# A change to a kernel

A Trainium2 kernel in raw Bass. Each change is traced through the code before it is run; then its result is given, and at the end why.

## The inputs

From the reference program:

~~~python
D_MODEL = 1024
BATCH = 1
SEQ = 512
DEPTH = 2
DEC_BATCH = 8
DEC_SEQ = 4
PAST_LEN = 256
PAGE_SIZE = 128
N_EVEN = (DEPTH + 1) // 2
N_ODD = DEPTH // 2
RET_HEADS = 4
RET_DK = 128
RET_DV = 128
RET_CHUNK = 128
RET_THETA = 10000.0
SG_GROUPS = 4
SG_CH = 128
SG_CHUNK = 128
RET_W = RET_HEADS * RET_DK
SG_W = SG_GROUPS * SG_CH
EVEN_IN = 4 * RET_W + 2 * SG_W
EVEN_OUT = RET_HEADS * RET_DV + SG_W
NSA_HEADS = 16
NSA_KV = 4
HEAD_DIM = D_MODEL // NSA_HEADS
NSA_REP = NSA_HEADS // NSA_KV
NSA_Q_W = NSA_HEADS * HEAD_DIM
NSA_KV_W = 6 * NSA_KV * HEAD_DIM
ODD_IN = NSA_Q_W + NSA_KV_W + 3 * NSA_HEADS
CMP_LEN = 32
CMP_STRIDE = 16
SEL_BLK = 64
SEL_TOPK = 16
SEL_QBLK = 64
WINDOW = 512
WIN_BLK = 128
ROPE_DIM = HEAD_DIM // 4
ROPE_THETA = 500000.0
ATTN_SCALE = HEAD_DIM ** -0.5
D_FF = ((8 * D_MODEL // 3 + 127) // 128) * 128
CONV_W = 3
EPS = 1e-6
NEG = -1e30
FORCE = 1e9
kernel_name = 'retnet_gmlp_nsa_convffn_hybrid_step'
~~~

The reference program's inputs, by name, type and shape:

~~~text
x_prompt: float32 [1, 512, 1024]
x_sample: float32 [8, 4, 1024]
state_ret: float32 [1, 8, 4, 128, 128]
cache_cmp: float32 [1, 20, 128, 2, 4, 64]
cache_sel: float32 [1, 20, 128, 2, 4, 64]
state_win: float32 [1, 8, 256, 2, 4, 64]
state_ffn: float32 [2, 8, 2, 5632]
page_table: int32 [8, 2]
norm_mix_pre: float32 [2, 1024]
norm_mix_post: float32 [2, 1024]
norm_ffn_pre: float32 [2, 1024]
norm_ffn_post: float32 [2, 1024]
e_w_in: float32 [1, 1024, 3072]
e_w_out: float32 [1, 1024, 1024]
e_sg_ln_g: float32 [1, 512]
e_sg_ln_b: float32 [1, 512]
e_sg_w: float32 [1, 4, 128, 128]
e_sg_b: float32 [1, 4, 128]
o_w_in: float32 [1, 1024, 2608]
o_w_out: float32 [1, 1024, 1024]
o_pe_k: float32 [1, 32, 64]
o_pe_v: float32 [1, 32, 64]
o_phi_k: float32 [1, 32, 64, 64]
o_phi_v: float32 [1, 32, 64, 64]
f_w_in: float32 [2, 1024, 5632]
f_conv_w: float32 [2, 3, 5632]
f_conv_b: float32 [2, 5632]
f_w_out: float32 [2, 2816, 1024]
~~~

## The kernel

This version passes the check below. Parts that the changes do not touch are left out, as marked.

~~~python
from contextlib import ExitStack
import numpy as np
import concourse.bass as bass
from concourse import mybir
F32 = mybir.dt.float32
F32R = mybir.dt.float32r
ALU = mybir.AluOpType
ACT = mybir.ActivationFunctionType
AX_X = mybir.AxisListType.X
P = 128
D = 1024
DC = D // P
SEQ, DB, DS = 512, 8, 4
NS = DB * DS
T = NS + SEQ
TH = T // 2
TQ = T // 4
NT = 1 + SEQ // P
# ... lines 19 to 21 left out
G, R, HD = 4, 4, 64
PAST, PAGE = 256, 128
# ... lines 24 to 27 left out
NCS = (PAST + DS - 32) // 16 + 1
# ... lines 29 to 34 left out
UNIT = 2048
# ... lines 36 to 38 left out
def tile_start(t):
    return 0 if t == 0 else NS + P * (t - 1)
def shape_constants():
# ... lines 42 to 89 left out
    pj = np.zeros((P, 2, NCS))
# ... lines 91 to 95 left out
def unit_plan():
    units = []
    for n in (10, 11, 4, 5, 0, 1, 2, 3, 8, 9, 6, 7):
        units.append(("even_in", 0, n, 5 if n in (4, 5, 10, 11) else 2))
    units += [("even_out", 0, n, 2) for n in range(4)]
    def ffn(layer):
        for half in range(2):
            for i in range(FH):
                units.append(("ffn_in", layer, (half, i), 2))
# ... lines 105 to 111 stand in the diff
UNITS = unit_plan()
FIRST_CHUNK = [sum(u[3] for u in UNITS[:n]) for n in range(len(UNITS) + 1)]
E_IN, E_OUT, F0 = 0, 12, 16
FFN_UNITS = 2 * (FH + DC)
O_IN = F0 + FFN_UNITS
O_OUT = O_IN + 11
F1 = O_OUT + 4
class Order:
    def __init__(self, eng, chain):
        self.eng, self.chain, self.count, self.last = eng, chain, {}, None
    def __call__(self, ins, sem=None):
        sem = self.chain if sem is None else sem
        self.count[id(sem)] = self.count.get(id(sem), 0) + 1
        ins.then_inc(sem, 1)
        self.last = (sem, self.count[id(sem)])
    def wait(self):
        self.eng.wait_ge(*self.last)
def build_program(nc, a, o):
    with ExitStack() as ctx:
        sems = {}
        def sem(name):
            if name not in sems:
                sems[name] = ctx.enter_context(nc.semaphore(name))
            return sems[name]
        place = {"at": 16512}
        def sb(name, shape, dt=F32, at=None):
            size = int(np.prod(shape[1:])) * 4
            size = (size + 31) // 32 * 32
            off = place["at"] if at is None else at
            assert off + size <= nc.sbuf_usable_end, (name, off, size)
            t = nc.alloc_sbuf_tensor_at(name, shape, dt, offset=off)
            if at is None:
                place["at"] = off + size
            return t
        xT = sb("xT", [P, DC, T])
        hH, hL = sb("hH", [P, DC, T], F32R), sb("hL", [P, DC, T], F32R)
        raw = sb("raw", [P, 2, UNIT])
        wH, wL = sb("wH", [P, 2, UNIT], F32R), sb("wL", [P, 2, UNIT], F32R)
# ... lines 150 to 155 left out
        vcs = sb("vcs", [2 * NCS, DB, P])
# ... lines 157 to 190 left out
        lnt_at = place["at"]
        lnt, lng, lnb = sb("lnt", [P, 512]), sb("lng", [P, 512]), sb("lnb", [P, 512])
        tril = sb("tril", [P, P])
        lns = sb("lns", [P, 4, NT * 4])
        vB = sb("vB", [NS, DB, P])
        s0 = sb("s0", [P, DB, 2, P])
        end_even = place["at"]
        place["at"] = lnt_at
        kNs = sb("kNs", [NS, RH, P])
        place["at"] = sin_at
        qds, inner_s = sb("qds", [P, RH, NS]), sb("inner_s", [NS, RH, NS])
        hsqs = [swp, cosE]
        place["at"] = R0
        xin = sb("xin", [P, NT, D])
        gin = sb("gin", [8, D])
        place["at"] = R0 + (DC + 2) * T * 4
        phiK, phiV = sb("phiK", [P, CL, P]), sb("phiV", [P, CL, P])
        cT = sb("cT", [P, 2, 2 * DB + 1, PAST])
        pages = sb("pages", [P, 4, 512], at=top - 2 * FH * P * 4)
        pe_in = sb("pe_in", [CL, 2, P], at=top - 2 * FH * P * 4 + 8192)
        assert place["at"] <= top - 2 * FH * P * 4 - DB * 2 * NCS * 4
        place["at"] = R0
        qN, kvN, gN = sb("qN", [P, NT, D]), sb("kvN", [P, NT, 3 * 512]), sb("gN", [P, NT, 48])
        cosO, sinO, rt = sb("cosO", [P, NT, 8]), sb("sinO", [P, NT, 8]), sb("rt", [P, 4, NT * 32])
        kcP, vcP, vcPt = sb("kcP", [P, 2, NCP]), sb("vcP", [NCP, 2, P]), sb("vcPt", [P, 2, NCP])
# ... lines 216 to 221 stand in the diff
        causal = sb("causal_sb", [P, SEQ])
        cmask, cvalid = sb("cmask", [P, 4, NCP]), sb("cvalid", [P, 4, NCP])
        cs, cmx, cpT = sb("cs", [P, R, NCP]), sb("cmx", [P, R]), sb("cpT", [NCP, R, P])
        negmax, rsum, rscale = sb("negmax", [P, 2]), sb("rsum", [P, 2]), sb("rscale", [P, 2])
        crs = sb("crs", [P, 2, R])
        qS = sb("qS", [P, DB, 2, 2, 32])
        gS, mask_new, pair_of = sb("gS", [P, DB, 3]), sb("mask_new_sb", [P, DB, NS]), sb("pair_of_sb", [P, 2, NCS])
        mask_s = sb("mask_s", [P, 2, KW])
        rows0 = sb("rows0", [P, 2, 2, NPG, 512], at=R0)
        rows1 = sb("rows1", [P, 2, 2, NPG, 512], at=R0 + (NT * D + 1536) * 4)
        row_slot = [rows0[:, 0], rows0[:, 1], rows1[:, 0], rows1[:, 1]]
        place["at"] = O1
        kTs = sb("kTs", [P, 2, 2, 2, KW])
        sms, prs, pTs = sb("sms", [P, 2, 2, KW]), sb("prs", [P, 2, 2, KW]), sb("pTs", [P, 2, 3, P])
        css, csm, cpb = sb("css", [P, DB, NCS]), sb("csm", [P, DB]), sb("cpb", [P, DB, 2, NCS])
        cpTs = sb("cpTs", [2 * NCS, DB, P])
        nms, rss, rsc = sb("nms", [P, DB, 2]), sb("rss", [P, DB, 3]), sb("rsc", [P, DB, 3])
        yout = sb("yout", [P, NT, D], at=R0 + DC * T * 4 + 64)
        gemm = [ctx.enter_context(nc.psum_tensor(f"gemm{n}", [P, 2, 512], F32)) for n in range(2)]
        misc = ctx.enter_context(nc.psum_tensor("misc", [P, 4, 512], F32))
        b4, b5, b6, b7 = (misc[:, n, :] for n in range(4))
        scratch = nc.dram_tensor("gate_scratch", (NS, 16, 3), F32).ap()
        def halves(ap):
            return ap.rearrange("p (a b) -> p a b", a=2)
# ... lines 246 to 249 left out
        gemm_done = sem("gemm_done")
        evacuated = [sem("evacuated0"), sem("evacuated1")]
# ... lines 252 to 254 left out
        root_ready, rec_ready, rstd_ready = sem("root_ready"), sem("rec_ready"), sem("rstd_ready")
        x_ready, y_scaled = sem("x_ready"), sem("y_scaled")
# ... lines 257 to 267 stand in the diff
        swapped, roped = sem("swapped"), sem("roped")
        k_turned, k_ready, in_done, in_ready, qd_ready = sem("k_turned"), sem("k_ready"), sem("in_done"), sem("in_ready"), sem("qd_ready")
# ... lines 270 to 279 left out
        gated_ready, act_hi, act_ready = sem("gated_ready"), sem("act_hi"), sem("act_ready")
        tail_set, tail_turned, tail_ev, rows_stored = sem("tail_set"), sem("tail_turned"), sem("tail_ev"), sem("rows_stored")
# ... lines 282 to 288 stand in the diff
        c_scored, c_sub, c_exped, c_ready, c_turned, c_ev = (sem("c_scored"), sem("c_sub"), sem("c_exped"), sem("c_ready"),
                                                             sem("c_turned"), sem("c_ev"))
        o_hi, o_lo = sem("o_hi"), sem("o_lo")
        rows_out_done, gates_out, gs_in, b_in = sem("rows_out_done"), sem("gates_out"), sem("gs_in"), sem("b_in")
# ... lines 293 to 299 left out
        out_turned, out_ev, out_stored = sem("out_turned"), sem("out_ev"), sem("out_stored")
        RS = misc[:, 1:3, 0:TH]
# ... lines 302 to 310 stand in the diff
        def heads_of(t, g):
            return qN[:, t, (g // 2) * 512:(g // 2) * 512 + 512].rearrange("p (r g d) -> p r g d", r=R, g=2)[:, :, g % 2, :]
        def sample_heads(z):
            j, g2, r2 = z // 4, (z // 2) % 2, z % 2
            c0 = 2 * (2 * j + g2)
            src = gemm[1][64 * g2:64 * g2 + 64, :, :].rearrange("p a (b j g r n) -> p (a b) j g r n", b=4, j=2, g=2, n=DS)
# ... lines 317 to 322 left out
        def unit_source(u):
# ... lines 324 to 328 left out
            elif kind == "odd_in":
# ... lines 330 to 371 left out
        def _(pe):
            order = Order(pe, pe_c)
            def turn(out, in_, sem_=None, k=P, base=0):
                ins = pe.transpose(out, in_, ident[base:base + k, base:base + k])
                if sem_ is not None:
                    order(ins, sem_)
                return ins
# ... lines 379 to 385 stand in the diff
                for n_k, k in enumerate(ks or range(nk)):
# ... lines 387 to 396 stand in the diff
                c = FIRST_CHUNK[u] + t
                take_slot(c)
                ts = tile_start(t)
                for k in range(DC):
                    if fill is not None:
                        pe.wait_ge(h_ready, DC * fill + k + 1)
                    wh, wl = wH[:, u % 2, k * 256:k * 256 + width], wL[:, u % 2, k * 256:k * 256 + width]
                    xh, xl = hH[:, k, ts:ts + P], hL[:, k, ts:ts + P]
                    for part, (x, w) in enumerate(((xh, wh), (xh, wl), (xl, wh))):
                        ins = pe.matmul(gemm[c % 2][:, 0, 0:width], x, w,
                                        start=(k == 0 and part == 0), stop=(k == DC - 1 and part == 2))
                order(ins, gemm_done)
            def unit(u):
                pe.wait_ge(lo_ready, u + 1)
            def square_sum(n, m, sq):
# ... lines 412 to 414 left out
                for q in range(4):
                    ins = pe.matmul(b4[32 * q:32 * q + 32, 0:TQ], mean_d[:, :], sq[m % 2][:, q * TQ:(q + 1) * TQ],
                                    start=(m == 0), stop=(m == DC - 1))
                order(ins, sq_used)
            def spread_rstd(n):
                pe.wait_ge(rec_ready, n + 1)
                for q in range(4):
                    ins = pe.matmul(misc[:, 1 + q // 2, (q % 2) * TQ:(q % 2 + 1) * TQ], spread[:, q, :], rr[:, :],
# ... lines 423 to 426 left out
            for dc in range(DC):
                if dc >= 2:
                    pe.wait_ge(xt_ready, dc - 1)
                for t in range(4):
                    turn(misc[:, dc % 2, t * P:(t + 1) * P], xin[:, t + 1, dc * P:(dc + 1) * P])
# ... lines 432 to 443 stand in the diff
                lo, hi = chunk_cols(c)
                pe.wait_ge(roped, 8)
                if c:
                    pe.wait_ge(s0_ready, c)
                for h in range(RH):
                    turn(b4[:, h * P:(h + 1) * P], kT[:, h, lo:hi], k_turned if h == RH - 1 else None)
                for h in range(RH):
                    ins = pe.matmul(b5[:, h * P:(h + 1) * P], kT[:, h, lo:hi], qT[:, h, lo:hi], start=True, stop=True)
                order(ins, in_done)
            def retention_values(c):
# ... lines 454 to 458 left out
                for h in range(RH):
                    ins = pe.matmul(b6[:, h * P:(h + 1) * P], vN[:, c + 1, h * P:(h + 1) * P], inner[:, h, :],
                                    start=True, stop=(c == 0))
                    if c:
                        ins = pe.matmul(b6[:, h * P:(h + 1) * P], st[:, h, :], qd[:, h, :], start=False, stop=True)
# ... lines 464 to 515 left out
            for n in range(12):
# ... lines 517 to 521 left out
                else:
                    for j in range(2):
                        feature_chunk(u, j, DC, hH, hL)
                        if n >= 8 and j == 0:
                            if n == 8:
                                pe.wait_ge(mix_ready, NT)
# ... lines 528 to 537 left out
            last = FIRST_CHUNK[E_OUT] - 1
            pe.wait_ge(evacuated[last % 2], last // 2 + 1)
            for h in range(RH):
                pe.wait_ge(hsq, h + 1)
                for n in range(2):
                    ins = pe.matmul(gemm[last % 2][32 * h:32 * h + 32, n, 0:TH], mean_k[:, :], hsqs[h % 2][:, n * TH:(n + 1) * TH],
# ... lines 544 to 548 left out
            for h in range(RH):
                if h:
                    pe.wait_ge(ret_ready, h)
# ... lines 552 to 558 stand in the diff
                    for z in range(2):
                        turn(b7[:, 32 * z:32 * z + CL], pe_in[:, z, :], pe_turned, k=CL)
                for n in (first, first + 1):
# ... lines 562 to 564 left out
                    for zj in range(4):
                        turn(misc[:, 1 + n % 2, zj * P:(zj + 1) * P], pages[:, n % 4, zj * P:(zj + 1) * P], page_turned if zj == 3 else None)
            def compress(z, l0, l1):
# ... lines 568 to 571 left out
                out = gemm[1][:, 0, 0:NBLK] if z else b7[:, 0:NBLK]
                for l in range(l0, l1):
                    ins = pe.matmul(out, (phiK, phiV)[z][:, l, :], cT[:, z, :, l:l + 16 * (NCS - 1) + 1:16],
                                    start=(l == 0), stop=(l == CL - 1))
                if l1 == CL:
                    order(ins, cmp_done)
            def project_out(first, fill, n):
                for i in range(4):
                    unit(first + i)
                    for j in range(2):
                        if fill and 2 * i + j:
# ... lines 583 to 605 left out
            def ffn(layer, fill, n):
                if layer == 0:
                    pe.wait_ge(cmp_ev, 1)
                    rows_in_turned(layer, 0, 4)
                    last = FIRST_CHUNK[F0] - 1
                    pe.wait_ge(evacuated[1], last // 2 + 1)
# ... lines 612 to 616 left out
                for half in range(2):
                    for i in range(FH):
# ... lines 619 to 621 left out
                        if i == 0 and half == 0:
                            pe.wait_ge(rows_ev, 3 * (layer + 1))
                            if layer == 0:
                                pe.wait_ge(cmp_ev, 2)
# ... lines 626 to 651 left out
            meet(pe, order, 2)
            def turn_rows():
                pe.wait_ge(o_ropes, 1)
                last = FIRST_CHUNK[O_IN + 2] - 1
                for c in (last - 1, last):
                    pe.wait_ge(evacuated[c % 2], c // 2 + 1)
                for z in range(4):
                    if z >= 2:
                        pe.wait_ge(cp_ev, z - 1)
                    for t in range(4):
                        turn(misc[:, z % 2, t * P:(t + 1) * P], kvN[:, t + 1, z * P:(z + 1) * P], cp_turned if t == 3 else None)
# ... lines 663 to 667 left out
                                    cPT[:, 2 * z:2 * z + 2, l:l + 16 * (NCP - 1) + 1:16], start=(l == 0), stop=(l == CL - 1))
                order(ins, cp_done)
# ... lines 670 to 677 stand in the diff
                    compress_prompt((n - 5) // 2)
                elif n == 8:
                    pe.wait_ge(cp_set, 2)
                    for j in range(2):
                        turn(b4[0:NCP, j * P:(j + 1) * P], vcPt[:, j, :], vp_turned if j else None)
            pe.wait_ge(o_ropes, 7)
            for z in range(8):
                turn(b6[:, z * NS:(z + 1) * NS], qN[0:NS, 0, z * P:(z + 1) * P], qs_turned if z == 7 else None, k=NS)
            meet(pe, order, 3)
            def scores(n):
                j, qt, g2, r, br = attention_unit(n)
                half = slice(64 * g2, 64 * g2 + 64)
                keys = (qt + 1) * P
                if n >= 2:
                    pe.wait_ge(masked, n - 1)
                if n % 8 == 0:
                    if n:
                        pe.wait_ge(c_sub, n // 8)
                    for rr_ in range(R):
                        ins = pe.matmul(b6[:, rr_ * NCP:(rr_ + 1) * NCP], qTj[half, rr_, qt * P:(qt + 1) * P], kcP[half, j, :], start=True, stop=True)
                    order(ins, c_scored)
                order(pe.matmul(gemm[0][:, n % 2, 0:keys], qTj[half, r, qt * P:(qt + 1) * P], (ksT, kwT)[br][half, j, 0:keys],
                                start=True, stop=True), s_done)
            def turn_probs(n):
# ... lines 702 to 705 left out
                for kt in range(qt + 1):
                    turn(gemm[1][:, n % 2, kt * P:(kt + 1) * P], pr[:, n % 2, kt * P:(kt + 1) * P], p_turned if kt == qt else None)
                if n % 8 == 0:
# ... lines 709 to 712 left out
                    for r in range(R):
                        turn(b7[0:NCP, r * P:(r + 1) * P], cs[:, r, :], c_turned if r == R - 1 else None)
            def mix_values(n):
# ... lines 716 to 718 left out
                if n % 8 == 0 and grp >= 2:
                    pe.wait_ge(o_lo, grp - 1)
# ... lines 721 to 751 left out
            def rows_turn(b):
                pe.wait_ge(row_in[b % 4], 48 * (b // 4 + 1))
                for br in range(2):
# ... lines 755 to 757 left out
                    for j in range(2):
                        for pg in range(NPG):
                            ins = turn(misc[:, br, (2 * j + pg) * P:(2 * j + pg + 1) * P], row_slot[b % 4][:, br, pg, j * P:(j + 1) * P])
                    order(ins, ks_turned)
            def sample_scores(b):
                for br in range(2):
# ... lines 764 to 767 left out
                    for j in range(2):
                        ins = pe.matmul(gemm[0][64 * j:64 * j + 64, br, 0:KW], qS[:, b, j, :, :],
                                        kTs[:, b % 2, br, j, :], start=True, stop=True)
                    order(ins, ss_done)
            for z in range(4):
                turn(misc[:, 2, z * NS:(z + 1) * NS], kvN[0:NS, 0, (2 * (z // 2) + 2) * 256 + (z % 2) * P:(2 * (z // 2) + 2) * 256 + (z % 2 + 1) * P],
                     kn_turned if z == 3 else None, k=NS)
            for b in range(DB):
                for j in range(2):
                    ins = pe.matmul(gemm[0][64 * j:64 * j + 64, 0, b * NCS:(b + 1) * NCS], qS[:, b, j, :, :], kcs[:, b, j, :], start=True, stop=True)
            order(ins, z_scored)
            rows_turn(0)
            pe.wait_ge(kn_ev, 2)
            pe.wait_ge(z_sub, 1)
            sample_scores(0)
            pe.wait_ge(z_ready, 1)
            for b in range(DB):
                turn(gemm[1][0:2 * NCS, b // 4, (b % 4) * P:(b % 4 + 1) * P], cpb[:, b, :, :].rearrange("p j m -> p (j m)"),
                     z_turned if b == DB - 1 else None)
            for b in range(DB):
                if b + 1 < DB:
                    rows_turn(b + 1)
                for br in range(2):
# ... lines 791 to 794 left out
                    for kt in range(3):
                        w = P if kt < 2 else NS
                        turn(misc[0:w, 2 + br, kt * P:(kt + 1) * P], prs[:, b % 2, br, kt * P:kt * P + w], ps_turned if kt == 2 else None)
# ... lines 798 to 802 left out
                for j in range(2):
                    at = (b % 4) * P + 64 * j
                    out = gemm[1][:, b // 4, at:at + 64]
                    for br in range(2):
                        for kt in range(3):
# ... lines 808 to 810 left out
                            else:
                                v = kvN[0:NS, 0, (2 * br + 3) * 256 + j * P:(2 * br + 3) * 256 + (j + 1) * P]
# ... lines 813 to 819 stand in the diff
                square_sum(6, m, sqm)
            spread_rstd(6)
            ffn(1, 4, 7)
            for m in range(DC):
                pe.wait_ge(x_ready, DC * FINAL_POST + m + 1)
                for half in range(2):
# ... lines 826 to 829 left out
                    for z, t in enumerate(tiles):
                        w = NS if t == 0 else P
                        turn(misc[0:w, 3 * (n % 2), z * P:(z + 1) * P],
                             xT[:, m, tile_start(t):tile_start(t) + w], out_turned if z == len(tiles) - 1 else None)
        @block.scalar
        def _(act):
            order = Order(act, act_c)
            def activate(out, in_, func, sem_=None, **kw):
                order(act.activation(out, in_, func, **kw), sem_)
            def split_hi(u):
# ... lines 840 to 842 left out
                if u >= 2:
                    act.wait_ge(gemm_done, FIRST_CHUNK[u - 1])
# ... lines 845 to 854 left out
            def fill_hi(fill, k, src, first=0):
                if k == first and fill:
                    act.wait_ge(gemm_done, FIRST_CHUNK[FILL_AFTER[fill]])
# ... lines 858 to 862 left out
            def chunk_ready(c):
                act.wait_ge(gemm_done, c + 1)
                return gemm[c % 2]
            for dc in range(DC):
                act.wait_ge(xt_turned, dc + 1)
                activate(xT[:, dc, NS:T], misc[:, dc % 2, :], ACT.Copy, xt_ready)
            act.wait_ge(gain_ready, 2)
# ... lines 870 to 875 left out
            for n in range(12):
                u = E_IN + n
                split_hi(u + 1)
                what = UNITS[u][2]
                for j in range(UNITS[u][3]):
                    c = FIRST_CHUNK[u] + j
                    if what < 4:
                        rc = 2 * what + j
                        ps = chunk_ready(c)
# ... lines 885 to 919 left out
            def take_blocks(z):
                ps = gemm[1][:, 0, :] if z else b7
                act.wait_ge(cmp_done, z + 1)
# ... lines 923 to 927 left out
            def project_out(first, n):
                for i in range(4):
                    split_hi(first + i + 1)
                    for j in range(2):
# ... lines 932 to 935 left out
                        act.wait_ge(evacuated[c % 2], c // 2 + 1)
# ... lines 937 to 945 left out
            def ffn(layer, n):
                first = F0 if layer == 0 else F1
                for b in range(3):
                    act.wait_ge(rows_turned, 3 * layer + b + 1)
                    w = min(4, FH - 4 * b)
                    activate(rows_t[:, 4 * b:4 * b + w, :], b7[:, 0:w * P].rearrange("p (i r) -> p i r", i=w), ACT.Copy, rows_ev)
                    if layer == b == 0:
                        take_blocks(1)
                for half in range(2):
                    for i in range(FH):
                        u, e = first + half * (FH + DC) + i, (2 * layer + half) * FH + i
                        U = up[e % 2]
                        for j in range(2):
                            c = FIRST_CHUNK[u] + j
                            ps = chunk_ready(c)
# ... lines 961 to 963 left out
                            activate(U[:, j, 0:6 * DB].rearrange("p (b r) -> p b r", b=DB)[:, :, 2:6],
                                     ps[:, 0, 0:NS].rearrange("p (b r) -> p b r", b=DB), ACT.Copy)
                            activate(U[:, j, 50:50 + TH - NS], ps[:, 0, NS:TH], ACT.Copy)
                            activate(U[:, j, 50 + TH - NS:UW], ps[:, 1, 0:TH], ACT.Copy, evacuated[c % 2])
# ... lines 968 to 971 left out
                            act.wait_ge(evacuated[c % 2], c // 2 + 1)
                            activate(conv[:, j, :], U[:, j, 0:CW], ACT.Identity, tap0, bias=w[:, 19:20], scale=w[:, 16:17])
                            if j == 0:
# ... lines 975 to 981 stand in the diff
                        activate(conv[:, 0, :], conv[:, 0, :], ACT.Gelu_apprx_tanh, gelu_done)
                        act.wait_ge(gated_ready, e + 1)
                        if i == 0:
                            act.wait_ge(gemm_done, FIRST_CHUNK[first + half * (FH + DC)])
                        activate(aH[:, i, :], gated[:, :], ACT.Copy, act_hi)
                    tail_out(e, FH - 1, half, layer)
                    for m in range(DC):
                        u = first + half * (FH + DC) + FH + m
                        split_hi(u + 1)
                        c = FIRST_CHUNK[u]
                        if half == 0:
                            activate(halves(y[:, m, :]), chunk_ready(c)[:, :, 0:TH], ACT.Copy, evacuated[c % 2])
                        else:
                            act.wait_ge(evacuated[c % 2], c // 2 + 1)
                            square(n, m, y[:, m, :], sqf)
                root(n)
            def tail_out(e, i, half, layer):
# ... lines 999 to 1001 left out
                activate(rows_out[:, i * P:(i + 1) * P], b7[0:64, 0:P], ACT.Copy, tail_ev)
# ... lines 1003 to 1009 left out
            meet(act, order, 2)
            for n in range(11):
# ... lines 1012 to 1017 stand in the diff
                    if what < 4:
# ... lines 1019 to 1026 stand in the diff
                        activate(cPT[:, z, :], misc[:, z % 2, :], ACT.Copy, cp_ev)
                elif n in (5, 7):
# ... lines 1029 to 1032 left out
                elif n == 8:
                    act.wait_ge(vp_turned, 1)
                    activate(vcP[:, :, :], b4[0:NCP, 0:2 * P].rearrange("p (j e) -> p j e", j=2), ACT.Copy)
            meet(act, order, 3)
# ... lines 1037 to 1134 left out
        def _(dve):
# ... lines 1136 to 1147 left out
            def fill_lo(fill, k, src, first=0):
                dve.wait_ge(h_hi, DC * fill + (k - first) % DC + 1)
                order(dve.tensor_tensor(hL[:, k, :], src, hH[:, k, :].bitcast(F32), ALU.subtract), h_ready)
            def norm_fill(n, fill):
                rec(n)
                for k in range(DC + 1):
                    if k < DC:
                        order(dve.scalar_tensor_tensor(halves(y[:, k, :]), halves(xT[:, k, :]), gains[:, k, NORM_GAIN[n]:NORM_GAIN[n] + 1],
                                                       RS, ALU.mult, ALU.mult), ht_ready)
                    if k:
                        fill_lo(fill, k - 1, y[:, k - 1, :])
            def residual(n):
                rec(n)
                for k in range(DC + 1):
                    if k < DC:
                        order(dve.scalar_tensor_tensor(halves(y[:, k, :]), halves(y[:, k, :]), gains[:, k, NORM_GAIN[n]:NORM_GAIN[n] + 1],
                                                       RS, ALU.mult, ALU.mult), y_scaled)
                    if k:
                        dve.wait_ge(y_scaled, DC * (n // 2) + k)
                        order(dve.tensor_tensor(xT[:, k - 1, :], xT[:, k - 1, :], y[:, k - 1, :], ALU.add), x_ready)
# ... lines 1168 to 1174 stand in the diff
            meet(dve, order, 0)
            def gate_weights():
# ... lines 1177 to 1179 left out
                order(dve.tensor_tensor(wmS[:, :, :], b5[0:NS, 0:4 * NS].rearrange("p (g i) -> p g i", g=4),
                                        same_s[:, :].unsqueeze(1).to_broadcast([NS, 4, NS]), ALU.mult), gates_sev)
            def layer_norm():
                dve.wait_ge(e_in, E_LOADS)
                allx = svn[:, :, :].rearrange("p t (g c) -> p (t g) c", g=4)
                def per_group(row):
                    return lns[:, row, :].unsqueeze(2).to_broadcast([P, 4 * NT, P])
                order.wait()
                order(dve.tensor_reduce(lns[:, 3, :], allx, AX_X, ALU.add))
                order.wait()
                order(dve.tensor_scalar(lns[:, 0, :], lns[:, 3, :], -1.0 / P, None, ALU.mult))
                order.wait()
                order(dve.tensor_tensor(allx, allx, per_group(0), ALU.add))
                for t in range(NT):
                    order.wait()
                    order(dve.tensor_tensor(lnt[:, :], svn[:, t, :], svn[:, t, :], ALU.mult))
                    order.wait()
                    order(dve.tensor_reduce(lns[:, 1, 4 * t:4 * t + 4], by4(lnt[:, :]), AX_X, ALU.add),
                          ln_var if t == NT - 1 else None)
            def layer_norm_scaled():
# ... lines 1200 to 1204 left out
                order.wait()
                order(dve.tensor_tensor(allx, allx, per_group(3), ALU.mult))
                for op, vec in ((ALU.mult, lng), (ALU.add, lnb)):
                    order.wait()
                    order(dve.tensor_tensor(svn[:, :, :], svn[:, :, :], vec[:, :].unsqueeze(1).to_broadcast([P, NT, 512]), op),
                          svn_ready if vec is lnb else None)
            def rope(c, what, j):
# ... lines 1212 to 1218 left out
                order.wait()
# ... lines 1220 to 1259 left out
            def mix_tokens():
                for c in range(NT):
                    dve.wait_ge(mixed, c + 1)
                    w = NS if c == 0 else P
                    ps = misc[:, c % 2, 0:4 * w].rearrange("p (g i) -> p g i", g=4)
# ... lines 1265 to 1270 left out
            for n in range(12):
                u = E_IN + n
                split_lo(u + 1)
                what = UNITS[u][2]
# ... lines 1275 to 1301 left out
            last = FIRST_CHUNK[E_OUT] - 1
            dve.wait_ge(evacuated[last % 2], last // 2 + 1)
# ... lines 1304 to 1320 left out
            def ffn(layer):
                first = F0 if layer == 0 else F1
                for half in range(2):
                    for i in range(FH):
                        u, e = first + half * (FH + DC) + i, (2 * layer + half) * FH + i
                        U = up[e % 2]
                        for j in range(2):
# ... lines 1328 to 1330 left out
                            order.wait()
# ... lines 1332 to 1357 left out
            order.wait()
            meet(dve, order, 2)
            for n in range(11):
                u = O_IN + n
                split_lo(u + 1)
                what = UNITS[u][2]
                if what in (4, 6, 8, 0, 1, 2, 3):
                    last = FIRST_CHUNK[u + 1] - 1
                    dve.wait_ge(evacuated[last % 2], last // 2 + 1)
                    dve.wait_ge(o_in, ODD_LOADS)
                    if what < 4:
                        x = qN[:, :, (what // 2) * 512:(what // 2) * 512 + 512].rearrange("p t (r g d) -> p t r g d", r=R, g=2)[:, :, :, what % 2, :]
                    else:
                        x = kvN[:, :, (what - 4) * 256:(what - 3) * 256].rearrange("p t (g d) -> p t g d", g=G)
                    x1, x2 = x[:, :, :, 0:8], x[:, :, :, 8:16]
                    ta, tb, tc, td = (rt[:, z, :].rearrange("p (t h d) -> p t h d", t=NT, h=4) for z in range(4))
                    cos = cosO[:, :, :].unsqueeze(2).to_broadcast([P, NT, 4, 8])
                    sin = sinO[:, :, :].unsqueeze(2).to_broadcast([P, NT, 4, 8])
                    for dst, p1, p2 in ((ta, x1, cos), (tb, x2, sin), (tc, x2, cos), (td, x1, sin)):
                        order(dve.tensor_tensor(dst, p1, p2, ALU.mult))
                    order.wait()
                    order(dve.tensor_tensor(x1, ta, tb, ALU.subtract))
                    order(dve.tensor_tensor(x2, tc, td, ALU.add), o_ropes)
                    order.wait()
            dve.wait_ge(cp_done, 2)
            order(dve.memset(qS[:, :, :, :, :], 0.0))
            dve.wait_ge(qs_turned, 1)
            order.wait()
            for j in range(2):
                for g2 in range(2):
                    half = slice(64 * g2, 64 * g2 + 64)
                    order(dve.tensor_copy(qS[half, :, j, g2, 0:16].rearrange("p b (r n) -> p r b n", r=R),
                                          b6[half, j * P:(j + 1) * P].rearrange("p (r b n) -> p r b n", r=R, b=DB)))
            meet(dve, order, 3)
            def mask(n):
                _, qt, _, _, _ = attention_unit(n)
                keys = (qt + 1) * P
                dve.wait_ge(s_done, n + 1)
                if n >= 2:
                    dve.wait_ge(exped, n - 1)
                order(dve.tensor_tensor_reduce(sm[:, n % 2, 0:keys], gemm[0][:, n % 2, 0:keys], causal[:, SEQ - keys:SEQ], -SCALE, BIG,
                                               ALU.add, ALU.min, negmax[:, n % 2:n % 2 + 1]), masked)
                if n % 8 == 0:
# ... lines 1401 to 1404 left out
                    order(dve.tensor_tensor(cs[:, :, :], b6[:, 0:R * NCP].rearrange("p (r m) -> p r m", r=R),
                                            cmask[:, qt, :].unsqueeze(1).to_broadcast([P, R, NCP]), ALU.add))
                    order.wait()
                    order(dve.tensor_reduce(cmx[:, :], cs[:, :, :], AX_X, ALU.max))
                    order.wait()
                    order(dve.tensor_tensor(cs[:, :, :], cs[:, :, :], cmx[:, :].unsqueeze(2).to_broadcast([P, R, NCP]), ALU.subtract), c_sub)
            def scale(n):
# ... lines 1412 to 1416 left out
                order.wait()
                gate = gN[:, qt + 1, (br + 1) * 16 + g * R + r:(br + 1) * 16 + g * R + r + 1]
                order(dve.tensor_scalar(pr[:, n % 2, 0:keys], pr[:, n % 2, 0:keys], rscale[:, n % 2:n % 2 + 1], gate, ALU.mult, ALU.mult), scaled)
                if n % 8 == 0:
                    dve.wait_ge(c_exped, n // 8 + 1)
                    order(dve.tensor_reduce(crs[:, 0, :], cs[:, :, :], AX_X, ALU.add))
                    order.wait()
                    order(dve.tensor_tensor(cs[:, :, :], cs[:, :, :], cvalid[:, qt, :].unsqueeze(1).to_broadcast([P, R, NCP]), ALU.mult))
                    order(dve.reciprocal(crs[:, 1, :], crs[:, 0, :]))
                    order.wait()
                    order(dve.tensor_tensor(crs[:, 0, :], crs[:, 1, :], gN[:, qt + 1, g * R:(g + 1) * R], ALU.mult))
                    order.wait()
# ... lines 1429 to 1461 left out
            order.wait()
# ... lines 1463 to 1465 left out
            order.wait()
            order(dve.reciprocal(rsc[:, :, 2], rss[:, :, 2]))
            order.wait()
            dve.wait_ge(gs_in, GS_LOADS)
            order(dve.tensor_tensor(rsc[:, :, 2], rsc[:, :, 2], gS[:, :, 0], ALU.mult))
            order.wait()
            order(dve.tensor_tensor(css[:, :, :], css[:, :, :], rsc[:, :, 2].unsqueeze(2).to_broadcast([P, DB, NCS]), ALU.mult))
            order.wait()
# ... lines 1474 to 1476 left out
            for b in range(DB):
# ... lines 1478 to 1485 left out
                for br in range(2):
# ... lines 1487 to 1489 left out
                    order.wait()
# ... lines 1491 to 1502 left out
        def _(pool):
# ... lines 1504 to 1559 left out
            def ffn(layer):
                order(pool.memset(rows_in[:, :], 0.0))
                if layer == 0:
                    order.wait()
                    load_ffn_rows(layer)
                    pool.wait_ge(cmp_ev, 2)
# ... lines 1566 to 1568 left out
                order.wait()
# ... lines 1570 to 1573 left out
                for half in range(2):
                    for i in range(FH):
# ... lines 1576 to 1585 left out
                        for j in range(2):
                            c = FIRST_CHUNK[first + half * (FH + DC) + i] + j
                            pool.wait_ge(evacuated[c % 2], c // 2 + 1)
# ... lines 1589 to 1598 left out
            meet(pool, order, 2)
            for dst, src in ((cosO[:, :, :], a["cos_odd"].rearrange("p (t d) -> p t d", t=NT)),
                             (sinO[:, :, :], a["sin_odd"].rearrange("p (t d) -> p t d", t=NT))):
# ... lines 1602 to 1604 left out
            order.wait()
# ... lines 1606 to 1611 left out
            for br, name in enumerate(("cmp_rows", "sel_rows", "win")):
                dst = o[f"{name}_prompt"][0, 0].rearrange("(t p) z g d -> p t (z g d)", p=P)
                pool.dma_start(dst, kvN[:, 1:NT, 512 * br:512 * br + 512]).then_inc(rows_out_done, 16)
                if br < 2:
                    dst = o[f"{name}_sample"][0].rearrange("b s z g d -> (b s) (z g d)")
                    pool.dma_start(dst, kvN[0:NS, 0, 512 * br:512 * br + 512]).then_inc(rows_out_done, 16)
# ... lines 1618 to 1632 stand in the diff
            order.wait()
            for g in range(G):
                for r in range(R):
                    at = 32 * g + DS * r
                    pool.dma_start(gS[at:at + DS, :, :], scratch.rearrange("(b n) h e -> n h b e", b=DB)[:, g * R + r, :, :]).then_inc(gs_in, 16)
# ... lines 1638 to 1651 left out
            meet(pool, order, 4)
# ... lines 1653 to 1662 left out
            for m0, m1 in ((0, 4), (4, 7), (7, 8)):
                pool.wait_ge(out_ev, 2 * m1)
                cols = slice(m0 * P, m1 * P)
                pool.dma_start(o["y_prompt"][0].rearrange("(t p) d -> p t d", p=P)[:, :, cols], yout[:, 1:NT, cols]).then_inc(out_stored, 16)
# ... lines 1667 to 1704 left out
~~~

## The check

Each version is built for the chip and then run in the instruction-level simulator with its race detector on. The run must end, and the outputs must be finite and agree with the reference within bounds. A version can fail by a data race, a semaphore race, a deadlock, NaN or inf, wrong values, a read of memory that it has not written, or a refusal by the build. The simulator fills memory that was never written with NaN and refuses most reads of bytes that still belong to an earlier tile. The race detector takes semaphore waits and drains, with what follows from them, as order. Queue order serves between TensorE's matmuls and transposes, except in the row-tile case below; on another engine it does not order a compute instruction's write after an earlier compute instruction's read, whatever the distance. It also counts as data races, when nothing orders them, two engines on one PSUM bank and 32-partition quadrant, reads included; two matmuls from different row tiles of one tiling mode into one bank and quadrant; and two Pool instructions in which different Q7 cores both read or both write the same 16 partitions, the cores being counted from each operand's start partition. A wait on an engine's compute instruction covers its earlier compute instructions. Most reads of SBUF or PSUM bytes last written under another tensor's name are refused, padding included.

## Change 1, to the kernel above

~~~diff
--- before.py
+++ after.py
@@ -105,7 +105,7 @@
             for m in range(DC):
                 units.append(("ffn_out", layer, (half, m), 1))
     ffn(0)
-    units.extend(("odd_in", 0, n, 5) for n in (4, 5, 6, 7, 8, 9, 0, 1, 2, 3, 10))
+    units.extend(("odd_in", 0, n, 1 if n == 10 else 5) for n in (4, 5, 6, 7, 8, 9, 0, 1, 2, 3, 10))
     units.extend(("odd_out", 0, n, 2) for n in range(4))
     ffn(1)
     return units
@@ -216,6 +216,7 @@
         O1 = place["at"]
         phiK2, phiV2 = sb("phiK2", [P, CL, P]), sb("phiV2", [P, CL, P])
         cPT = sb("cPT", [P, 4, SEQ])
+        gT = sb("gT", [48, T], at=place["at"] - 4 * SEQ * 4)
         place["at"] = O1
         qTj, ksT, kwT = sb("qTj", [P, R, SEQ]), sb("ksT", [P, 2, SEQ]), sb("kwT", [P, 2, SEQ])
         sm, pr, pT = sb("sm", [P, 2, SEQ]), sb("pr", [P, 2, SEQ]), sb("pT", [P, 2, SEQ])
@@ -257,11 +258,11 @@
         pe_c, act_c, dve_c, pool_c = sem("pe_chain"), sem("act_chain"), sem("dve_chain"), sem("pool_chain")
         loads, x_in = sem("first_loads"), sem("x_in")
         consts = sem("consts_set")
-        xt_turned, xt_ready, gain_turned, gain_ready = sem("xt_turned"), sem("xt_ready"), sem("gain_turned"), sem("gain_ready")
+        xt_turned, xt_ready, gain_ready = sem("xt_turned"), sem("xt_ready"), sem("gain_ready")
         phi_in, page_in = sem("phi_in"), [sem(f"page_in{n}") for n in range(4)]
         page_turned, page_ev, pe_in_land = sem("page_turned"), sem("page_ev"), sem("pe_in_land")
         pe_clear, phi_clear, pe_turned, pe_ev, bias_ev = sem("pe_clear"), sem("phi_clear"), sem("pe_turned"), sem("pe_ev"), sem("bias_ev")
-        cmp_done, cmp_ev, vct_turned, vct_ev = sem("cmp_done"), sem("cmp_ev"), sem("vct_turned"), sem("vct_ev")
+        cmp_done, cmp_ev, vct_turned = sem("cmp_done"), sem("cmp_ev"), sem("vct_turned")
         e_in = sem("e_in")
         gate_turned, gate_ready, gates_s, gates_sev = sem("gate_turned"), sem("gate_ready"), sem("gates_s"), sem("gates_sev")
         ln_var, ln_root, svn_ready = sem("ln_var"), sem("ln_root"), sem("svn_ready")
@@ -282,7 +283,7 @@
         o_in, o_ropes = sem("o_in"), sem("o_ropes")
         cp_turned, cp_ev, cp_done, cp_set, vp_turned = (sem("cp_turned"), sem("cp_ev"), sem("cp_done"), sem("cp_set"),
                                                                sem("vp_turned"))
-        qs_turned = sem("qs_turned")
+        qs_turned, g_turned, g_ready = sem("qs_turned"), sem("g_turned"), sem("g_ready")
         qk_turned, qk_ev = sem("qk_turned"), sem("qk_ev")
         s_done, masked, exped, scaled, p_turned = sem("s_done"), sem("masked"), sem("exped"), sem("scaled"), sem("p_turned")
         p_ev, v_done = [sem("p_ev0"), sem("p_ev1")], sem("v_done")
@@ -302,9 +303,9 @@
         N_BAR = 4
         MIX_FIRST = (4, 5, 6, 7, 0, 1, 2, 3)
         block = ctx.enter_context(nc.Block())
-        def meet(eng, order, n, wait=True):
+        def meet(eng, order, n):
             order(eng.drain(), phase)
-            if wait:
+            if eng is nc.gpsimd:
                 eng.wait_ge(phase, N_BAR * (n + 1))
         FILL_AFTER = [0, E_OUT, F0, O_IN, F1]
         NORM_GAIN = [0, 2, 4, 6, 1, 3, 5, 7]
@@ -379,7 +380,7 @@
             def take_slot(c):
                 if c >= 2:
                     pe.wait_ge(evacuated[c % 2], c // 2)
-            def feature_chunk(u, j, nk, xh, xl, fill=None, ks=None):
+            def feature_chunk(u, j, nk, xh, xl, fill=None, ks=None, m=P):
                 c = FIRST_CHUNK[u] + j
                 width = P if nk == FH else 256
                 take_slot(c)
@@ -387,10 +388,10 @@
                     if fill is not None:
                         pe.wait_ge(h_ready, DC * fill + n_k + 1)
                     at = k * width + (j * P if width == 256 else 0)
-                    wh, wl = wH[:, u % 2, at:at + P], wL[:, u % 2, at:at + P]
+                    wh, wl = wH[:, u % 2, at:at + m], wL[:, u % 2, at:at + m]
                     for part, (w, x) in enumerate(((wh, xh), (wh, xl), (wl, xh))):
                         for n in range(2):
-                            ins = pe.matmul(gemm[c % 2][:, n, 0:TH], w, x[:, k, n * TH:(n + 1) * TH],
+                            ins = pe.matmul(gemm[c % 2][0:m, n, 0:TH], w, x[:, k, n * TH:(n + 1) * TH],
                                             start=(n_k == 0 and part == 0), stop=(n_k == nk - 1 and part == 2))
                 order(ins, gemm_done)
             def token_chunk(u, t, width=256, fill=None):
@@ -432,12 +433,12 @@
                 turn(misc[:, 2, dc * NS:(dc + 1) * NS], xin[0:NS, 0, dc * P:(dc + 1) * P], xt_turned, k=NS)
             pe.wait_ge(loads, LOADS)
             for dc in range(DC):
-                turn(misc[:, 3, dc * 8:(dc + 1) * 8], gin[:, dc * P:(dc + 1) * P], gain_turned if dc == DC - 1 else None, k=8)
+                turn(misc[:, 3, dc * 8:(dc + 1) * 8], gin[:, dc * P:(dc + 1) * P], xt_turned if dc == DC - 1 else None, k=8)
             pe.wait_ge(xt_ready, DC)
             for m in range(DC):
                 square_sum(0, m, sqm)
             spread_rstd(0)
-            meet(pe, order, 0, wait=False)
+            meet(pe, order, 0)
             def chunk_cols(c):
                 return (NS + P * c, NS + P * (c + 1))
             def retention_scores(c):
@@ -552,7 +553,7 @@
                 for n in range(2):
                     ins = pe.matmul(misc[:, 2 + n, 0:TH], spread[:, h, :], kT[:, 1, n * TH:(n + 1) * TH], start=True, stop=True)
                 order(ins, hspread)
-            meet(pe, order, 1, wait=False)
+            meet(pe, order, 1)
             def turn_pages(first):
                 if first == 0:
                     pe.wait_ge(pe_in_land, 64)
@@ -670,8 +671,15 @@
             for n in range(11):
                 u = O_IN + n
                 unit(u)
-                for t in range(NT):
-                    token_chunk(u, t, 48 if n == 10 else 256, 3 if n == t == 0 else None)
+                if n == 10:
+                    feature_chunk(u, 0, DC, hH, hL, m=48)
+                    c = FIRST_CHUNK[u]
+                    pe.wait_ge(evacuated[c % 2], c // 2 + 1)
+                    for t in range(NT):
+                        turn(b5[:, 48 * t:48 * t + 48], gT[:, tile_start(t):tile_start(t) + P], g_turned if t == NT - 1 else None, k=48)
+                else:
+                    for t in range(NT):
+                        token_chunk(u, t, fill=3 if n == t == 0 else None)
                 if n == 3:
                     turn_rows()
                 elif n in (5, 7):
@@ -813,7 +821,7 @@
                             pe.matmul(out, v, pTs[0:k, br, kt, 64 * j:64 * j + 64], start=(br == 0 and kt == 0), stop=False)
                     ins = pe.matmul(out, vcs[:, b, :], cpTs[:, b, 64 * j:64 * j + 64], start=False, stop=True)
                 order(ins, os_done)
-            meet(pe, order, 5, wait=False)
+            meet(pe, order, 5)
             pe.wait_ge(o_lo, 16 + 8)
             project_out(O_OUT, None, 5)
             for m in range(DC):
@@ -975,7 +983,7 @@
                                 split_hi(u + 1)
                                 if e == 0:
                                     act.wait_ge(vct_turned, 1)
-                                    activate(vcs[:, :, :], misc[0:2 * NCS, 1:3, :].rearrange("p a (b e) -> p (a b) e", b=4), ACT.Copy, vct_ev)
+                                    activate(vcs[:, :, :], misc[0:2 * NCS, 1:3, :].rearrange("p a (b e) -> p (a b) e", b=4), ACT.Copy)
                                 if i:
                                     tail_out(e - 1, i - 1, half, layer)
                         act.wait_ge(conv_done, 2 * e + 1)
@@ -1012,6 +1020,12 @@
                 u = O_IN + n
                 split_hi(u + 1)
                 what = UNITS[u][2]
+                if what == 10:
+                    c = FIRST_CHUNK[u]
+                    activate(halves(gT[:, :]), chunk_ready(c)[0:48, :, 0:TH], ACT.Sigmoid, evacuated[c % 2])
+                    act.wait_ge(g_turned, 1)
+                    activate(gN[:, :, :], b5[:, 0:48 * NT].rearrange("p (t e) -> p t e", t=NT), ACT.Copy, g_ready)
+                    continue
                 for t in range(NT):
                     c = FIRST_CHUNK[u] + t
                     ps = chunk_ready(c)[:, 0, :]
@@ -1019,8 +1033,6 @@
                         activate(heads_of(t, what), ps[:, 0:256].rearrange("p (r d) -> p r d", r=R), ACT.Copy, evacuated[c % 2])
                     elif what < 10:
                         activate(kvN[:, t, (what - 4) * 256:(what - 3) * 256], ps[:, 0:256], ACT.Copy, evacuated[c % 2])
-                    else:
-                        activate(gN[:, t, :], ps[:, 0:48], ACT.Sigmoid, evacuated[c % 2])
                 if n == 3:
                     for z in range(4):
                         act.wait_ge(cp_turned, z + 1)
@@ -1168,7 +1180,7 @@
                 order.wait()
             dve.wait_ge(xt_turned, DC)
             order(dve.tensor_copy(xT[:, :, 0:NS], misc[:, 2, 0:DC * NS].rearrange("p (c t) -> p c t", c=DC)), gain_ready)
-            dve.wait_ge(gain_turned, 1)
+            dve.wait_ge(xt_turned, DC + 1)
             order(dve.tensor_copy(gains[:, :, :], misc[:, 3, 0:DC * 8].rearrange("p (c t) -> p c t", c=DC)), gain_ready)
             split_lo(0)
             norm_fill(0, 0)
@@ -1618,15 +1630,12 @@
                 else:
                     for b in range(DB):
                         pool.dma_start(win_out[b, PAST:KS, :], kvN[DS * b:DS * (b + 1), 0, 512 * br:512 * br + 512]).then_inc(rows_out_done, 16)
-            last = FIRST_CHUNK[O_IN + 11] - 1
-            for c in (last - 4,):
-                pool.wait_ge(evacuated[c % 2], c // 2 + 1)
-            pool.wait_ge(evacuated[last % 2], last // 2 + 1)
-            for e in range(3):
-                pool.dma_start(scratch[:, :, e], gN[0:NS, 0, 16 * e:16 * e + 16], allow_slow_non_contiguous=True).then_inc(gates_out, 16)
             meet(pool, order, 3)
             for dst, src in ((causal[:, :], a["causal"]), (cmask[:, :, :], by4(a["cmp_mask"])), (cvalid[:, :, :], by4(a["cmp_valid"]))):
                 pool.dma_start(dst, src).then_inc(b_in, 16)
+            pool.wait_ge(g_ready, 1)
+            for e in range(3):
+                pool.dma_start(scratch[:, :, e], gN[0:NS, 0, 16 * e:16 * e + 16], allow_slow_non_contiguous=True).then_inc(gates_out, 16)
             pool.wait_ge(gates_out, 48)
             order(pool.memset(gS[:, :, :], 0.0))
             order(pool.memset(mask_s[:, :, :], 0.0))
~~~

### Trace

1. Hunks in order.
- Unit `odd_in` 10 goes from 5 chunks to 1, so `FIRST_CHUNK` moves by -4 from O_OUT on.
- New SBUF name `gT` [48, T] at `place["at"] - 4 * SEQ * 4`, the start of `cPT`.
- `gain_turned` and `vct_ev` go; the gain turn now increments `xt_turned`. `g_turned` and `g_ready` are added.
- `meet` waits only for `nc.gpsimd`; ACT and DVE lose all barrier waits, PE those of meets 2 and 3.
- `feature_chunk` gains `m`. For n == 10 PE makes a [48, TH] x 2 product in a gemm slot, then five transposes from `gT` to `b5`.
- ACT: Sigmoid to `gT`, Copy from `b5` to `gN`.
- DVE waits `xt_turned` DC + 1.
- Pool: gate stores move behind meet 3 and behind `g_ready`.

2. Chunk count. O_IN was 55 chunks and is 51. PE does one `order(ins, gemm_done)` in the n == 10 `feature_chunk`, and ACT increments `evacuated[c % 2]` once. All later indices come from `FIRST_CHUNK`. The removed Pool wait with `last - 4` also assumed five chunks. The counts agree.

3. Gain semaphore. PE increments `xt_turned` once per dc (8 in all), then once more after the gains. ACT waits 1 to 8, DVE 8 and then 9. The increments all come from PE in program order, so value 9 can only be the gain turn. `vct_ev` shows no printed wait; the left-out lines cannot be checked for one.

4. Operands of the new product. `wH[:, u % 2, at:at + 48]` with at = k*256 is what `token_chunk` read for width 48. Output `gemm[c % 2][0:48, n, 0:272]` fits one 2 KiB bank for each n. ACT reads `[0:48, :, 0:TH]` after `gemm_done` c + 1 and writes `halves(gT)`, shape [48, 2, 272]. The transposes take [48, 128] at columns 0, 32, 160, 288, 416 (ends at 544 = T) to [128, 48] at `b5` columns 0..240, within one bank. The identity slice is 48 x 48. PE waits `evacuated` for the chunk before it reads `gT`. Legal and written before read. For t = 0, rows 32..127 now hold the sigmoids of prompt tokens, finite values.

5. Does `gT` overwrite live `cPT` data? The `cPT` reads are in `compress_prompt` at n = 5 and 7, earlier on PE. ACT's write waits for the later n = 10 `gemm_done`, and MATMULs start and complete in program order (the Trainium skill's TensorE page). Closed for `cPT`.

6. What else lies on the bytes of `gT`? `place["at"]` returns to O1 for the attention set, so it must be added up. `phiK2` and `phiV2` take 2 x 32*128*4 = 32768 (CL = 32, as the loop over windows of 32 with stride 16 indicates). So `cPT` and `gT` start at O1 + 32768, and `gT` ends at +32768 + 544*4 = +34944.
The second set:
- `qTj` 8192, `ksT` 4096, `kwT` 4096: +16384.
- `sm`, `pr`, `pT`, 4096 each: +28672.
- `causal` 2048: +30720.
- `cmask`, `cvalid`, with NCP = 31 (31 + 16*30 = 511 is the last column of SEQ): 496 padded to 512 each: +31744.
- `cs` 512: +32256; `cmx` 32: +32288.
- `cpT` 4*128*4 = 2048: +34336.
- `negmax`, `rsum`, `rscale`, `crs`, 32 each: +34464.
- `qS` 8*2*2*32*4 = 4096: +34464 to +38560.
So `qS` and `gT` share +34464 to +34944, 480 bytes in partitions 0..47. These are `gT` columns 424..543. `cpT` shares bytes too.

7. Who writes `qS`, and when? After its n loop DVE runs `dve.wait_ge(cp_done, 2)` and then `order(dve.memset(qS[:, :, :, :, :], 0.0))`. The wait on `qs_turned` follows the memset. `cp_done` 2 is PE's second compression, at n == 7, three units before the gate chunk. It covered `cPT`'s last readers; it says nothing about `gT`.

8. Could another DVE wait before the memset cover `gT`? Last trips of the DVE loop:
- n = 9 (what 3): waits `evacuated` for the last chunk of unit O_IN + 9, then ropes.
- n = 10: only `split_lo(O_IN + 11)`; `what in (4, 6, 8, 0, 1, 2, 3)` is false. The body of `split_lo` is left out. Its ACT partner `split_hi(O_IN + 11)` waits `gemm_done` at `FIRST_CHUNK[O_IN + 10]`, units up to O_IN + 9, and comes before ACT's Sigmoid on its queue. A wait on that split therefore reaches no later ACT instruction.
So neither ACT's Sigmoid into `gT` nor PE's five transposes are ordered before the memset. In the other direction, ACT's write waits on PE's `gemm_done`; PE's n == 10 unit needs `lo_ready` for O_IN + 10, which DVE gives before its n = 9 ropes, earlier than the memset. PE waits `o_ropes` 7 only after the gate transposes. Neither direction is closed.

9. Effect on a schedule. Memset first: ACT leaves sigmoids in the start of `qS`, and the later `tensor_copy` fills only matching halves and columns 0:16, so some zeros stay spoiled. Memset late: part of `gT` may be zero before it is transposed. In both cases a DVE write and an ACT write meet unordered, and so do a DVE write and a PE read.

10. The dropped waits, briefly. Could Pool's `phase` wait be met by wrong increments? PE's meet 1 needs even-layer work, ACT and DVE at meet 3 need the `o_in` loads and `vp_turned`, and the loads behind each Pool meet appear to gate the next phase, though the issuing lines are partly left out. If `pool` is `nc.gpsimd`, as the two names are used interchangeably in this style, no certain semaphore race shows. `cpT` is written by ACT only after `c_turned`, which PE issues after its `gT` reads; that overlap closes.

11. Gate stores. Pool waits `g_ready` 1, incremented by the ACT copy into `gN`, so `gN[0:NS, 0, ...]` has landed. DVE's `gN` reads in `scale` follow ACT's later probabilities. This closes.

12. Weighing. The overlap of `gT` with the first 480 bytes of `qS` is certain by addition, and the printed waits leave the accesses unordered on every schedule. Spoiled values could follow, but the race detector meets the unordered accesses first. The barrier changes are a lesser risk of the same kind. Forecast: a data race between DVE's memset of `qS` and ACT's write or PE's read of `gT`.

Verdict before the run: it fails with a data race (chance of passing: 5 in 100).

### Result

The version failed with a data race.

~~~text
RaceCondition: Single-core race (core 0)
WRITE(gT_134) without proper synchronization with prior op WRITE(qS_151) which is DVE instruction #488, but this WRITE is only synchronized with DVE instructions through #480.
Prior Instruction I-17410 : DVE Memset wait:S[cp_done]>=2 out=[dt.float32@qS_151_set:[[1024, 128], [1, 1024]]] mode=Const constant=0  update:S[dve_chain]++1
Current Instruction I-14795 : ACT Activation wait:S[gemm_done]>=155 out=[dt.float32@gT_134_set:[[544, 48], [1, 544]]] in=[dt.float32@gemm0_set:[[1024, 48], [512, 2], [1, 272]], 0, 1, 0] func=ActivationFunctionType.Sigmoid  update:S[evacuated0]++1
~~~

## Trying a fix

Steps 6 to 8 found it: DVE #488, the qS_151 memset behind cp_done 2, meets ACT's gT_134 Sigmoid behind gemm_done 155. The memset needs g_turned 1. The same slip recurs where PE reuses misc banks after its meet 3, unordered by the printed waits.

~~~diff
--- before.py
+++ after.py
@@ -693,4 +693,6 @@
                 turn(b6[:, z * NS:(z + 1) * NS], qN[0:NS, 0, z * P:(z + 1) * P], qs_turned if z == 7 else None, k=NS)
             meet(pe, order, 3)
+            pe.wait_ge(g_ready, 1)
+            pe.wait_ge(qs_turned, 5)
             def scores(n):
                 j, qt, g2, r, br = attention_unit(n)
@@ -1393,4 +1395,5 @@
                     order.wait()
             dve.wait_ge(cp_done, 2)
+            dve.wait_ge(g_turned, 1)
             order(dve.memset(qS[:, :, :, :, :], 0.0))
             dve.wait_ge(qs_turned, 1)
@@ -1400,5 +1403,5 @@
                     half = slice(64 * g2, 64 * g2 + 64)
                     order(dve.tensor_copy(qS[half, :, j, g2, 0:16].rearrange("p b (r n) -> p r b n", r=R),
-                                          b6[half, j * P:(j + 1) * P].rearrange("p (r b n) -> p r b n", r=R, b=DB)))
+                                          b6[half, j * P:(j + 1) * P].rearrange("p (r b n) -> p r b n", r=R, b=DB)), qs_turned)
             meet(dve, order, 3)
             def mask(n):
~~~

PE raises g_turned after waiting for ACT's evacuation, so the memset follows both gT accesses. PE's g_ready wait covers ACT's bank reads; its qs_turned wait counts one PE and four DVE increments, covering DVE's b6 reads. No printed wait forms a cycle. The dropped barriers may still expose a fault in left-out attention or sample lines, which is the main risk. Chance of passing: 62 in 100.

The patched version failed with a data race.

~~~text
PsumBankConflict: PSUM bank conflict (core 0): PE WRITE(misc) and the earlier Activation READ(misc) both use PSUM bank 5, partitions 0-31, and nothing orders them: the earlier instruction is Activation instruction #781 and engine PE is only synchronized with Activation instructions through #780. Two engines may not access one 2048-byte PSUM bank within the same 32-partition quadrant at the same time, reads included and whether or not their bytes overlap (here partitions 0-127 on Activation and 0-127 on PE): the bank is one single-ported RAM per partition and the hardware does not arbitrate. On trn2 the NEFF runs to completion and NRT reports TRAINIUM_NC_ERROR_TYPE_PSUM_COLLISION (NRT_EXEC_COMPLETED_WITH_ERR, code 1004), a colliding read can return corrupted data and a colliding Activation or DVE write is mostly dropped; measured for every pairing of a PE write, an Activation read or write and a DVE read or write in one block, clean across quadrants and across banks. Order the two with a semaphore wait, or put them on different banks. (neuron-cc's scheduler fences such pairs, in a pas
~~~

### A second try, on top of the first

The run shows the first cause cured: the gT and qS race is gone, and a fault it hid appears. The message, cut near its end, sets PE's 128-partition write to misc bank 5, b5, against ACT read #781, with PE ordered only through #780. b5's last printed ACT read before attention is covered by g_ready. Later, mix_values waits for o_lo grp - 1 when reusing a slot, so the last such wait of the 16 groups is for o_lo 14, and rows_turn(0) fills misc[:, 0] and misc[:, 1]. ACT #781 is likely the last group's o_hi read, in left-out lines. Removing PE's meet wait, formerly supplied at meet 4, exposed this. PE needs o_lo 16: DVE's last split likely follows ACT's, so it covers both readers. Waiting before the kn_turned transposes also protects bank 6.

~~~diff
--- before.py
+++ after.py
@@ -780,4 +780,5 @@
                                         kTs[:, b % 2, br, j, :], start=True, stop=True)
                     order(ins, ss_done)
+            pe.wait_ge(o_lo, 16)
             for z in range(4):
                 turn(misc[:, 2, z * NS:(z + 1) * NS], kvN[0:NS, 0, (2 * (z // 2) + 2) * 256 + (z % 2) * P:(2 * (z // 2) + 2) * 256 + (z % 2 + 1) * P],
~~~

The 128 attention units form 16 groups, matching the later wait for 16 + 8. Once o_lo reaches 16, the prompt readers of misc have finished, and sample work that follows PE's new wait inherits that order. The eight later increments depend on PE's sample results, so none precedes this wait. The identity of ACT #781 is inferred, and left-out work after meets 4 or 5 could hide another race. Chance of passing: 72 in 100.

The patched version passed the check.

The run confirms that the three groups of waits together satisfy the check; it was not run on a chip. They cure the reported races by ordering the accesses. Neither PE wait after meet 3 was tested alone, nor was it shown that ACT #781 is the last `o_hi` read, a guess at left-out lines. Among what is given up are overlaps of the `qS` memset with the gate chunk, and of the first sample transposes with the last group's splits. `gT` still shares bytes with later names. The printed lines show no further place to mend for certain.

## Why change 1 failed

The deciding rule is the check's: accesses of two engines to the same bytes, at least one of them a write, need an order made by waits or drains. Before the change there was no `gT`: ACT wrote the gates straight into `gN`, so `cp_done` was enough for the memset.

The second fault falls under the check's bank rule: two engines on one PSUM bank and quadrant race, reads included. The Trainium skill's PSUM page likewise asks for a semaphore guard by bank and quadrant. PE's barrier wait, most likely the one at a left-out meet 4, protected the bank before.

A chip could be harmed by the first fault too, depending on timing, because its engines run independently without a semaphore. If the memset goes first, sigmoids stay in `qS` where zeros are needed. If it goes between ACT's write and PE's transposes, prompt gates become zero (not run).

The trace in hindsight. Steps 6 to 8 decided the first fault and hold. Recounted: 32768, 34464, 34944, 480 bytes and `gT` columns 424 to 543.

Step 1 is probably short by one: Pool's `meet(pool, order, 4)` waits for 4 * 5 increments of `phase`, so PE most likely has a meet 4 in the left-out lines, and loses that wait too. Step 4 says that rows 32 to 127 of t = 0 "now" hold sigmoids of prompt tokens, but the old `token_chunk` took the same 128 columns, so they held them before. Steps 6 and 10 pass over `negmax`, `rsum`, `rscale` and `crs`, at 34336 to 34464, which also lie inside `gT`; for `negmax`, DVE's wait on `s_done` comes after PE's reads of `gT`.

Step 10 looked at semaphore counts and SBUF bytes, and did not go through the PSUM banks that PE reuses once its barrier waits are gone. The second run showed a race of that kind, and the patched version, with `pe.wait_ge(o_lo, 16)` added, no longer has it. Step 12 called the barrier changes a lesser risk, yet they needed a repair of their own.

One pair stays unsettled: `scores(0)` writes `b6` while DVE may still copy `qS` from `b6`. The printed lines of the failing version show no wait between them; left-out lines might. In the patched version the wait for `qs_turned` 5 orders the pair, but no run tested the rest without it.

NCP and CL were inferred, and the body of `split_lo` is left out; the first message settles that no hidden wait orders DVE's memset before ACT's write.

To carry over. When a new buffer is laid over an old one by a byte offset, add up every later set of names that reuses the region, and for each sharer find the waits or drains that order its first write against the new buffer's write and reads. A wait that covered the old tenant's last reader need not cover the new one's. When barrier waits are removed, do the same for each PSUM bank that is reused across the barrier.
